# A change to a kernel

A Trainium2 kernel in raw Bass. Each change is traced through the code before it is run; then its result is given, and at the end why.

## The inputs

From the reference program:

~~~python
D_MODEL = 2048
BATCH = 1
SEQ = 256
DEPTH = 2
GRID_W = 64
CTX_LEN = 256
N_MIXERS = 2
N_SSD = (DEPTH + 1) // 2
N_MLA = DEPTH // 2
SSD_EXPAND = 2
D_INNER = SSD_EXPAND * D_MODEL
SSD_HEAD_DIM = 64
SSD_HEADS = D_INNER // SSD_HEAD_DIM
SSD_GROUPS = 8
SSD_STATE = 128
SSD_CONV = 5
SSD_CHUNK = 128
SSD_GN = SSD_GROUPS * SSD_STATE
CONV_CH = D_INNER + 2 * SSD_GN
SSD_IN = 2 * D_INNER + 2 * SSD_GN + 2 * SSD_HEADS
DT_MIN = 1e-3
DT_MAX = 1e-1
MLA_HEADS = 16
Q_RANK = 512
KV_RANK = 512
QK_NOPE = 128
QK_ROPE = 64
V_DIM = 128
MLA_GATE = MLA_HEADS * V_DIM
MLA_IN = Q_RANK + KV_RANK + QK_ROPE + MLA_GATE
ATTN_BLOCK = 128
ROPE_BASE = 10000.0
ALPHA = (2 * DEPTH) ** 0.25
BETA = (8 * DEPTH) ** -0.25
LN_EPS = 1e-5
RMS_EPS = 1e-6
kernel_name = 'hybrid_ssd_mla_deepnorm_prefix'
_drawn_inputs = setup_inputs
def setup_inputs(seed: int = 0) -> dict:
    key = jax.random.key(seed)
    ks = iter(jax.random.split(key, 40))
    def nrm(shape, scale):
        return jax.random.normal(next(ks), shape, jnp.float32) * scale
    def unif(shape, lo, hi):
        return jax.random.uniform(next(ks), shape, jnp.float32, lo, hi)
    dt0 = jnp.exp(unif((N_SSD, 2, SSD_HEADS), math.log(DT_MIN), math.log(DT_MAX)))
    return {
        'x': nrm((BATCH, SEQ, D_MODEL), 1.0),
        'c': nrm((BATCH, D_MODEL), 1.0),
        'ctx': nrm((BATCH, CTX_LEN, D_MODEL), 1.0),
        'c_ctx': nrm((D_MODEL,), 1.0),
        'ada_w': nrm((DEPTH, D_MODEL, 3 * D_MODEL), D_MODEL ** -0.5),
        'ada_b': nrm((DEPTH, 3 * D_MODEL), 0.02),
        'ln_g': 1.0 + nrm((DEPTH, D_MODEL), 0.05),
        'ln_b': nrm((DEPTH, D_MODEL), 0.02),
        'ssd_w_in': nrm((N_SSD, D_MODEL, SSD_IN), D_MODEL ** -0.5),
        'ssd_conv_w': nrm((N_SSD, SSD_CONV, CONV_CH), SSD_CONV ** -0.5),
        'ssd_conv_b': nrm((N_SSD, CONV_CH), 0.02),
        'ssd_dt_bias': dt0 + jnp.log(-jnp.expm1(-dt0)),
        'ssd_a_log': jnp.log(unif((N_SSD, 2, SSD_HEADS), 1.0, 16.0)),
        'ssd_d': 1.0 + nrm((N_SSD, SSD_HEADS), 0.1),
        'ssd_norm_w': 1.0 + nrm((N_SSD, D_INNER), 0.05),
        'ssd_w_out': nrm((N_SSD, D_INNER, D_MODEL), BETA * D_INNER ** -0.5),
        'mla_w_in': nrm((N_MLA, D_MODEL, MLA_IN), D_MODEL ** -0.5),
        'mla_q_norm': 1.0 + nrm((N_MLA, Q_RANK), 0.05),
        'mla_kv_norm': 1.0 + nrm((N_MLA, KV_RANK), 0.05),
        'mla_w_uq': nrm((N_MLA, Q_RANK, MLA_HEADS * (QK_NOPE + QK_ROPE)), Q_RANK ** -0.5),
        'mla_w_ukv': nrm((N_MLA, KV_RANK, MLA_HEADS * (QK_NOPE + V_DIM)), KV_RANK ** -0.5),
        'mla_w_o': nrm((N_MLA, MLA_GATE, D_MODEL), BETA * MLA_GATE ** -0.5),
    }
def setup_inputs(seed=0):
    import zlib
    import numpy as np
    out = dict(_drawn_inputs(seed))
    spreads = {}
    factors = {'ctx': 3.468,
     'ada_b': 5.238,
     'ssd_conv_b': 8.0,
     'ssd_d': 8.0,
     'ssd_norm_w': 5.28,
     'mla_q_norm': 8.0,
     'mla_kv_norm': 8.0}
    for name, (base, spread) in spreads.items():
        noise = np.random.default_rng([zlib.crc32(name.encode()), seed]).standard_normal(out[name].shape)
        drawn = base * np.exp(spread * noise) if base else spread * noise
        out[name] = __import__('jax').numpy.asarray(drawn.astype(out[name].dtype))
    for name, factor in factors.items():
        out[name] = (out[name] * factor).astype(out[name].dtype)
    return out
~~~

## The kernel

This version passes the check below. Parts that the changes do not touch are left out, as marked.

~~~python
from contextlib import ExitStack
import numpy as np
import concourse.bass as bass
from concourse import mybir
F32 = mybir.dt.float32
F32R = mybir.dt.float32r
ALU = mybir.AluOpType
ACT = mybir.ActivationFunctionType
AX = mybir.AxisListType
P = 128
D = 2048
KT = D // P
T = 512
TC = 256
NC = T // P
GROUPS = 8
GT = 4
HG = 8
HD = 64
TAPS = 5
RING = 4
UNIT = 1024
RANK = 512
HEADS = 16
SCALE = (128 + 64) ** -0.5
ALPHA = 4 ** 0.25
LN_EPS = 1e-5
RMS_EPS = 1e-6
SKIP = -1e30
DT_UNITS = 2
PROJ_UNITS = 20
WOUT_AT = DT_UNITS + GROUPS * PROJ_UNITS
WOUT_UNITS = 16
MLA_AT = WOUT_AT + 4 * WOUT_UNITS
GATE_UNITS = 32
LATENT_UNITS = 18
HEAD_AT = MLA_AT + GATE_UNITS + LATENT_UNITS
HEAD_UNITS = 7
WO_AT = HEAD_AT + 4 * HEAD_UNITS
WO_UNITS = 8
UNITS = WO_AT + 4 * WO_UNITS
SPLIT_AHEAD = 3
ADA0 = 32
ADA_TILES = 96
ADA0_RING = 6
ADA_PER_GROUP = 8
CONV_AT = 0
NORM_AT = CONV_AT + GROUPS * 36
ADA0_AT = NORM_AT + 32
ADAL_AT = ADA0_AT + 32
LNG_AT = ADAL_AT + 64
LNB_AT = LNG_AT + 16
QN_AT = LNB_AT + 16
KVN_AT = QN_AT + 4
COND_AT = KVN_AT + 4
PARS = COND_AT + 32
DT_ROW, WST_ROW, ECS_ROW, ETOT_ROW, NCS_ROW, A_ROW, D_ROW = 0, 8, 16, 24, 32, 40, 48
LINKS_PER_GROUP = 44
STEPS = [(0, 0), (0, 1), (0, 2), (0, 3), (1, 1), (1, 0), (1, 3), (1, 2)]
READS_STATE = [n for n in range(8) if n not in (0, 4)]
MAKES_STATE = [n for n in range(8) if n not in (3, 7)]
SUM_BANK = [3, 6]
X_BANK = [6, 7, 4, 5]
class Step:
    def __init__(self, eng, sem):
        self.eng, self.sem, self.base, self.n = eng, sem, 0, 0
    def link(self, ins):
        self.n += 1
        ins.then_inc(self.sem, 1)
        self.eng.wait_ge(self.sem, self.base + self.n)
    def enter(self, i, start, per):
        self.base, self.n = i * per + start, 0
    def leave(self, turns, start, per):
        assert self.n == per, f"{self.n} links in a turn"
        self.base, self.n = start + turns * per, 0
def program(nc, hbm):
    with ExitStack() as ctx:
        def sem(name):
            return ctx.enter_context(nc.semaphore(name))
        place = [-(-nc.sbuf_base // 32) * 32]
        def sb(name, shape, dtype=F32):
            t = nc.alloc_sbuf_tensor_at(name, [P] + shape, dtype, offset=place[0])
            place[0] += int(np.prod(shape)) * 4
            place[0] = -(-place[0] // 32) * 32
            assert place[0] <= nc.sbuf_usable_end, (name, place[0])
            return t
# ... lines 87 to 100 left out
        ub = sb("ub", [KT, 2])
        stat = sb("stat", [64])
        region_u = place[0]
        u_hi = sb("u_hi", [KT, T], F32R)
# ... lines 105 to 172 left out
        ps = ctx.enter_context(nc.psum_tensor("ps", [P, 8, T], F32))
# ... lines 174 to 179 left out
        hi_ready, lo_ready, w_used = sem("hi_ready"), sem("lo_ready"), sem("w_used")
# ... lines 181 to 188 left out
        pads_clear, tile_full, tile_evac, pad_ready = (
            sem("pads_clear"), sem("tile_full"), sem("tile_evac"), sem("pad_ready"))
# ... lines 191 to 211 left out
        g1_full, g1_taken = sem("g1_full"), sem("g1_taken")
        gt_full, gt_taken = sem("gt_full"), sem("gt_taken")
        lat_full, lat_taken, sq_ready, sq_used = (
            sem("lat_full"), sem("lat_taken"), sem("sq_ready"), sem("sq_used"))
# ... lines 216 to 223 left out
        pt_full, pt_ready, o_full, o_taken, ogh_ready, ogl_ready = (
            sem("pt_full"), sem("pt_ready"), sem("o_full"), sem("o_taken"),
            sem("ogh_ready"), sem("ogl_ready"))
        out_taken, rows1_loaded, fvar_ready, froot_ready, out_ready, stored = (
            sem("out_taken"), sem("rows1_loaded"), sem("fvar_ready"), sem("froot_ready"),
            sem("out_ready"), sem("stored"))
        dve_step, act_step = sem("dve_step"), sem("act_step")
        block = ctx.enter_context(nc.Block())
        @block.sync
        def _(sp):
            def load_unit(s, slot, first=False):
                if not first:
                    sp.wait_ge(lo_ready, s - RING + 1)
                sp.dma_start(raw[:, slot, :], hbm["stream"][s]).then_inc(raw_loaded[slot], 16)
# ... lines 238 to 249 left out
            for s in range(RING):
                load_unit(s, s, first=True)
            sp.wait_ge(u_ready, KT)
            sp.dma_start(y[:, 0, 0:128], hbm["dt_bias"].to_broadcast([P, 128])).then_inc(rows_loaded, 16)
# ... lines 254 to 256 left out
                load_unit(s, s % RING)
            def load_ada(g, t):
                for half in range(2):
                    if t:
                        sp.wait_ge(ada_used, g * 2 * ADA_PER_GROUP + (2 * t + half - 1))
                    elif not isinstance(g, int) or g > 0:
                        sp.wait_ge(ada_used, g * 2 * ADA_PER_GROUP)
                    sp.dma_start(ada[:, half], hbm["ada"][g * ADA_PER_GROUP + (ADA0 + t)][
                        :, half * 8:half * 8 + 8, :]).then_inc(ada_loaded[half], 16)
            def load_group(g, proj):
                for j in range(PROJ_UNITS):
                    if proj:
                        load_unit(DT_UNITS + PROJ_UNITS * (g + 1) + j, (DT_UNITS + j) % RING)
                    if j == 1:
                        load_ada(g, 0)
                    elif j % 2 == 0 and j >= 8:
                        load_ada(g, j // 2 - 3)
                load_ada(g, ADA_PER_GROUP - 1)
            with sp.Fori(0, GROUPS - 1) as i:
                load_group(i, True)
            for s in range(WOUT_AT, WOUT_AT + RING):
                load_unit(s, s % RING)
            load_group(GROUPS - 1, False)
            sp.wait_ge(w_used, WOUT_AT)
            for g in range(GROUPS):
                if g >= GROUPS - 1:
                    sp.wait_ge(y_spilled, 16 * GROUPS)
                elif g == 0:
                    sp.wait_ge(y_spilled, 16 * (GROUPS - 1))
                sp.dma_start(y_all[:, g * GT:g * GT + GT, :], hbm["y"][g]).then_inc(y_loaded, 16)
            sp.wait_ge(y_normed, GROUPS)
            sp.wait_ge(ada_taken, GROUPS)
            for n, rows in enumerate((r_c, r_x)):
                sp.dma_start(rows[:], hbm["x_tm"][2 * n:2 * n + 2].rearrange("c p n -> p c n")).then_inc(
                    res_loaded, 16)
            with sp.Fori(0, 2) as i:
                for b in range(2):
                    for u in range(WOUT_UNITS):
# ... lines 295 to 299 left out
            sp.dma_start(trig[:], hbm["trig"]).then_inc(trig_loaded, 16)
            with sp.Fori(0, (UNITS - MLA_AT - RING) // RING - 1) as i:
                for q in range(RING):
                    load_unit(i * RING + (MLA_AT + RING + q), (MLA_AT + q) % RING)
# ... lines 304 to 313 left out
        def _(pool):
            with pool.Fori(0, UNITS // RING) as i:
                for q in range(RING):
                    pool.wait_ge(hi_ready, i * RING + q + 1)
                    nc.gpsimd.tensor_tensor(w_lo[:, q], raw[:, q], w_hi[:, q].bitcast(F32),
                                            ALU.subtract).then_inc(lo_ready, 1)
        @block.scalar
        def _(act):
            step = Step(act, act_step)
            def split_high(s, slot, turn=None, first=False):
                act.wait_ge(raw_loaded[slot], 16 * turn)
                if not first:
                    act.wait_ge(w_used, s - RING + 1)
                nc.scalar.activation(w_hi[:, slot], raw[:, slot], ACT.Copy).then_inc(hi_ready, 1)
            def split_at(base, off, n):
                s = base + off
                split_high(s if n is None else n * RING + s, s % RING,
                           turn=(s // RING + 1) if n is None else n + (s // RING + 1),
                           first=n is None and s < RING)
            act.wait_ge(par_loaded, 16)
            nc.scalar.activation(cond[:], par[:, COND_AT:COND_AT + 32].rearrange("p (k v) -> p k v", v=2),
# ... lines 335 to 346 left out
            def evac_tile(g, t):
                act.wait_ge(w_used, DT_UNITS + PROJ_UNITS * g + 2 * t + 2)
                if not (isinstance(g, int) and g == 0 and t < 2):
                    act.wait_ge(conv_done, 6 * g + t - 1)
                else:
                    act.wait_ge(pads_clear, 1)
                nc.scalar.activation(pad[:, t % 2, :, 2:2 + TC],
                                     ps[:, t % 4].rearrange("p (s n) -> p s n", s=2),
                                     ACT.Copy).then_inc(tile_evac, 1)
            def silu_tiles(g):
                for t in range(6):
                    act.wait_ge(conv_done, 6 * g + t + 1)
                    nc.scalar.activation(xbc[:, t], xbc[:, t], ACT.Silu).then_inc(silu_done, 1)
            def silu_z(g):
                for c in range(NC):
                    act.wait_ge(w_used, DT_UNITS + PROJ_UNITS * (g + 1))
                    nc.scalar.activation(sz[:, c], ps[:, c], ACT.Silu).then_inc(tile_evac, 1)
            for j in range(PROJ_UNITS):
                split_at(DT_UNITS, j + SPLIT_AHEAD, None)
                if j % 2 == 0 and 2 <= j < 14:
                    evac_tile(0, j // 2 - 1)
                if j == 5:
# ... lines 369 to 373 left out
            silu_z(0)
            def group(g, proj):
                for j in range(PROJ_UNITS):
                    if proj:
                        s = DT_UNITS + PROJ_UNITS + j + SPLIT_AHEAD
                        act.wait_ge(raw_loaded[s % RING], 16 * (s // RING + 1) + g * 16 * (PROJ_UNITS // RING))
                        act.wait_ge(w_used, g * PROJ_UNITS + (s - RING + 1))
                        nc.scalar.activation(w_hi[:, s % RING], raw[:, s % RING], ACT.Copy).then_inc(hi_ready, 1)
                        if j % 2 == 0 and 2 <= j < 14:
                            evac_tile(g + 1, j // 2 - 1)
                    if j == 1:
                        for c in range(NC):
                            act.wait_ge(xt_full, NC * g + c + 1)
                            act.wait_ge(gated, NC * g)
                            nc.scalar.activation(xtok[:, c], ps[:, X_BANK[c]], ACT.Copy).then_inc(xtok_ready, 1)
                    if j == 2:
                        act.wait_ge(bt_full, g + 1)
                        act.wait_ge(st_full, 6 * g)
                        nc.scalar.activation(btok[:].rearrange("p c n -> p (c n)"), ps[:, 6], ACT.Copy).then_inc(btok_ready, 1)
                    if 2 <= j < 18:
                        h = j - 2
                        d, c = STEPS[h // 2]
                        act.wait_ge(seg_full, 16 * g + h + 1)
                        act.wait_ge(slice_ready, g + 1)
                        act.wait_ge(yd_full, 16 * g + max(h - 1, 0))
                        for a in range(4):
                            hd = h % 2 * 4 + a
                            ins = nc.scalar.activation(em[:, h % 2, a], ps[:, 4, a * P:a * P + P], ACT.Exp,
                                                       bias=gt[:, NCS_ROW + 2 * c + d, hd:hd + 1])
                        ins.then_inc(decay_ready, 1)
                    if j in (13, 15, 17, 19):
                        m = (j - 13) // 2
                        c = STEPS[4 + m][1]
                        act.wait_ge(gated, NC * g + m + 1)
                        nc.scalar.activation(sz[:, c], y[:, c], ACT.Square,
                                             accum_out=stat[:, c:c + 1]).then_inc(sq_done, 1)
                act.wait_ge(var_ready, g + 1)
                nc.scalar.activation(stat[:, 8:12], stat[:, 4:8], ACT.Sqrt).then_inc(root_ready, 1)
                if proj:
                    silu_tiles(g + 1)
                    silu_z(g + 1)
                for k in range(GT):
                    act.wait_ge(yt_full, GT * g + k + 1)
                    act.wait_ge(y_spilled, 16 * g)
                    nc.scalar.activation(y_t[:, k], ps[:, 4 + k], ACT.Copy,
                                         scale=normg[:, k:k + 1]).then_inc(yt_evac, 1)
                act.wait_ge(yt_evac, GT * g + GT)
                act.dma_start(hbm["y"][g], y_t[:]).then_inc(y_spilled, 16)
            with act.Fori(0, GROUPS - 1) as i:
                group(i, True)
            group(GROUPS - 1, False)
            act.wait_ge(y_spilled, 16 * GROUPS)
            for b in range(4):
                act.wait_ge(g0_full, b + 1)
                nc.scalar.activation(gate0[:, 0, b * T:b * T + T], ps[:, b], ACT.Copy).then_inc(g0_taken_act, 1)
            def y_high(q_next, kt, slot):
                nc.scalar.activation(yr_hi[:, slot], y_all[:, kt:kt + 2], ACT.Copy).then_inc(yhi_ready, 1)
            act.wait_ge(y_loaded, 16 * GROUPS)
            y_high(0, 0, 0)
            with act.Fori(0, 2) as i:
                for b in range(2):
                    for u in range(WOUT_UNITS):
                        s = WOUT_AT + b * WOUT_UNITS + u + SPLIT_AHEAD
                        split_high(i * 2 * WOUT_UNITS + s, s % RING, turn=i * (2 * WOUT_UNITS // RING) + (s // RING + 1))
                        y_high(None, 2 * ((u + 1) % WOUT_UNITS), (u + 1) % 2)
            act.wait_ge(lnvar_ready, 1)
            nc.scalar.activation(stat[:, 20:24], stat[:, 16:20], ACT.Sqrt).then_inc(lnroot_ready, 1)
            for k in range(KT):
                act.wait_ge(utmp_ready, KT + k + 1)
                nc.scalar.activation(u_hi[:, k], utmp1[:, k % 2], ACT.Copy).then_inc(uhi_ready, 1)
            with act.Fori(0, 4) as i:
                for t in range(4):
                    for half in range(2):
# ... lines 447 to 449 left out
                    nc.scalar.activation(gates[:, bass.ds(i * 4 + t, 1), :].rearrange("p a n -> p (a n)"),
                                         ps[:, t, 0:TC], ACT.Silu).then_inc(gt_taken, 1)
            lat = MLA_AT + GATE_UNITS
            for j in range(LATENT_UNITS):
# ... lines 454 to 480 left out
            for b in range(4):
# ... lines 482 to 496 left out
                def exp_scores(n):
                    m = 8 * b + n
                    act.wait_ge(max_ready, m + 1)
                    if m >= 2:
                        act.wait_ge(pt_full, m - 1)
                    nc.scalar.activation(prob[:, n % 2], ps[:, 4 + n % 2], ACT.Exp, bias=stat[:, 32 + n:33 + n],
                                         scale=SCALE, accum_out=stat[:, 40 + n:41 + n]).then_inc(p_ready, 1)
                def gated_high(hh):
                    act.wait_ge(o_taken, 4 * b + hh + 1)
                    nc.scalar.activation(og_hi[:, 4 * b + hh], sq[:, hh % 2, 0:TC], ACT.Copy).then_inc(ogh_ready, 1)
                for n in range(8):
                    exp_scores(n)
                    if n % 2 == 1 and n >= 3:
                        gated_high(n // 2 - 1)
                gated_high(3)
            with act.Fori(0, 3) as i:
                for u in range(WO_UNITS):
                    s = WO_AT + u + SPLIT_AHEAD
# ... lines 515 to 517 left out
            act.wait_ge(fvar_ready, 1)
            nc.scalar.activation(stat[:, 28:30], stat[:, 24:26], ACT.Sqrt).then_inc(froot_ready, 1)
        @block.vector
        def _(dve):
            step = Step(dve, dve_step)
            link = step.link
            vec = nc.vector
            dve.wait_ge(const_loaded, 48)
# ... lines 526 to 529 left out
            link(vec.tensor_copy(skip[:].rearrange("p a b -> p (a b)"), utmp0[:, 0, 256:512]))
            vec.memset(stat[:], 0.0).then_inc(consts_ready, 1)
            dve.wait_ge(ada0_used, ADA0)
            link(vec.tensor_tensor(mod0[:], ps[:, 7, 0:64].rearrange("p (t v) -> p t v", v=2),
                                   par[:, ADA0_AT:ADA0_AT + 32].unsqueeze(2).to_broadcast([P, 32, 2]), ALU.add))
            link(vec.tensor_scalar(mod0[:, 16:32], mod0[:, 16:32], 1.0, None, ALU.add))
            def modulate(n, k, dst, src, scale, shift):
                if n >= 2:
                    dve.wait_ge(u_ready, n - 1)
                for s in range(2):
                    ins = vec.tensor_scalar(dst[:, s * TC:s * TC + TC], src[:, s * TC:s * TC + TC],
                                            scale[:, s:s + 1], shift[:, s:s + 1], ALU.mult, ALU.add)
                    if s == 0:
                        link(ins)
                return ins.then_inc(utmp_ready, 1)
            def low_u(n, k, src):
                dve.wait_ge(uhi_ready, n + 1)
                vec.tensor_tensor(u_lo[:, k], src, u_hi[:, k].bitcast(F32), ALU.subtract).then_inc(u_ready, 1)
# ... lines 548 to 587 left out
            def conv_weights(g_next):
                if isinstance(g_next, int):
                    src = par[:, CONV_AT + 36 * g_next:CONV_AT + 36 * g_next + 36]
                else:
                    src = par[:, bass.ds(g_next * 36 + CONV_AT, 36)]
                link(vec.tensor_copy(convg[:], src))
            def conv(g, t):
                out = xbc[:, t].rearrange("p (s n) -> p s n", s=2)
                dve.wait_ge(tile_evac, 10 * g + t + 1)
                if not (isinstance(g, int) and g == 0):
                    dve.wait_ge(xt_full, NC * g)
                    dve.wait_ge(bt_full, g)
# ... lines 600 to 610 left out
            for t in range(6):
                conv(0, t)
            def group(g, proj):
                if isinstance(g, int):
                    src = tab[:, :, g * HG:g * HG + HG]
                    nsrc = par[:, NORM_AT + GT * g:NORM_AT + GT * g + GT]
# ... lines 617 to 635 left out
                def scaled_x(n):
                    d, c = STEPS[n]
                    dve.wait_ge(xtok_ready, NC * g + NC)
                    dve.wait_ge(yd_full, 16 * g + 2 * n)
                    vec.tensor_tensor(heads(xdt[:]), heads(xtok[:, c]), per_head(DT_ROW + 2 * c + d),
                                      ALU.mult).then_inc(xdt_ready, 1)
                    if n in MAKES_STATE:
                        dve.wait_ge(st_full, 6 * g + len([m for m in MAKES_STATE if m < n]))
                        vec.tensor_tensor(heads(xw[:]), heads(xtok[:, c]), per_head(WST_ROW + 2 * c + d),
                                          ALU.mult).then_inc(xw_ready, 1)
                def masked(h):
                    c = STEPS[h // 2][1]
                    dve.wait_ge(decay_ready, 16 * g + h + 1)
                    vec.tensor_tensor(em[:, h % 2], em[:, h % 2], cbs[:, c].unsqueeze(1).to_broadcast([P, 4, P]),
                                      ALU.mult).then_inc(m_ready, 1)
                dve.wait_ge(cbs_ready, g + 1)
                scaled_x(0)
                for n in range(8):
# ... lines 654 to 679 left out
                    if n < 7:
                        scaled_x(n + 1)
                    if proj and 1 <= n < 7:
                        conv(g + 1, n - 1)
                dve.wait_ge(ada_used, g * 2 * ADA_PER_GROUP + 2 * ADA_PER_GROUP)
                if isinstance(g, int):
                    dst = modl[:, ADA_PER_GROUP * g:ADA_PER_GROUP * (g + 1), :]
                    bias = par[:, ADAL_AT + ADA_PER_GROUP * g:ADAL_AT + ADA_PER_GROUP * (g + 1)]
                else:
                    dst = modl[:, bass.ds(g * ADA_PER_GROUP, ADA_PER_GROUP), :]
                    bias = par[:, bass.ds(g * ADA_PER_GROUP + ADAL_AT, ADA_PER_GROUP)]
                vec.tensor_tensor(dst, ps[:, 5, 0:16].rearrange("p (t v) -> p t v", v=2),
                                  bias.unsqueeze(2).to_broadcast([P, ADA_PER_GROUP, 2]),
                                  ALU.add).then_inc(ada_taken, 1)
                dve.wait_ge(sq_done, NC * g + NC)
                vec.tensor_scalar(stat[:, 4:8], stat[:, 0:4], 1.0 / T, RMS_EPS, ALU.mult,
                                  ALU.add).then_inc(var_ready, 1)
                dve.wait_ge(root_ready, g + 1)
                link(vec.reciprocal(stat[:, 12:16], stat[:, 8:12]))
                for c in range(NC):
                    ins = vec.tensor_scalar(y[:, c], y[:, c], stat[:, 12 + c:13 + c], None, ALU.mult)
                ins.then_inc(y_normed, 1)
            start = step.base + step.n
            with dve.Fori(0, GROUPS - 1) as i:
                step.enter(i, start, LINKS_PER_GROUP)
                group(i, True)
            step.leave(GROUPS - 1, start, LINKS_PER_GROUP)
            group(GROUPS - 1, False)
            dve.wait_ge(y_spilled, 16 * GROUPS)
            for b in range(4):
                dve.wait_ge(g0_full, 4 + b + 1)
                vec.tensor_copy(gate0[:, 1, b * T:b * T + T], ps[:, 4 + b]).then_inc(g0_taken, 1)
            dve.wait_ge(g0_taken, 4)
            dve.wait_ge(g0_taken_act, 4)
            vec.memset(wtmp[:, 0], 0.0).then_inc(wo_taken, 2 * NC)
            def y_low(q_next, kt, slot):
                dve.wait_ge(yhi_ready, q_next)
                vec.tensor_tensor(yr_lo[:, slot], y_all[:, kt:kt + 2], yr_hi[:, slot].bitcast(F32),
                                  ALU.subtract).then_inc(ylo_ready, 1)
            y_low(1, 0, 0)
            start = step.base + step.n
            with dve.Fori(0, 2) as i:
                step.enter(i, start, 2 * NC)
                for b in range(2):
                    for u in range(WOUT_UNITS):
                        y_low(i * 2 * WOUT_UNITS + (b * WOUT_UNITS + u + 2), 2 * ((u + 1) % WOUT_UNITS), (u + 1) % 2)
                    dve.wait_ge(res_loaded, 32)
                    for c in range(NC):
# ... lines 728 to 731 left out
                        vec.scalar_tensor_tensor(out=rows, in0=rows, scalar=ALPHA, in1=wtmp[:, c % 2],
                                                 op0=ALU.mult, op1=ALU.add).then_inc(wo_taken, 1)
            step.leave(2, start, 2 * NC)
            def normalise(rows, n, var_sem, root_sem, at):
                for c in range(n):
                    for q in range(4):
                        ins = vec.bn_stats(bn[:, c, 6 * q:6 * q + 6], rows[c][:, q * T:q * T + T])
                    link(ins)
                    link(vec.bn_aggr(stat[:, 48 + 2 * c:50 + 2 * c], bn[:, c]))
                    ins = vec.tensor_scalar(stat[:, at + c:at + c + 1], stat[:, 49 + 2 * c:50 + 2 * c], LN_EPS, None, ALU.add)
                ins.then_inc(var_sem, 1)
                dve.wait_ge(root_sem, 1)
                link(vec.reciprocal(stat[:, 56:56 + n], stat[:, at + 4:at + 4 + n]))
            dve.wait_ge(wo_taken, NC * 6)
            rows = [r_c[:, 0], r_c[:, 1], r_x[:, 0], r_x[:, 1]]
            normalise(rows, 4, lnvar_ready, lnroot_ready, 16)
            for c in range(4):
                vec.tensor_scalar(rows[c], rows[c], stat[:, 48 + 2 * c:49 + 2 * c], stat[:, 56 + c:57 + c],
                                  ALU.subtract, ALU.mult).then_inc(ln_ready, 1)
            link(vec.tensor_scalar(us[:], modl[:, 32:48], 1.0, None, ALU.add))
# ... lines 752 to 794 left out
            for b in range(4):
# ... lines 796 to 808 left out
                def max_scores(n):
                    m = 8 * b + n
                    dve.wait_ge(s_full, m + 1)
                    link(vec.reduce_max(stat[:, 32 + n:33 + n], ps[:, 4 + n % 2], AX.X))
                    vec.tensor_scalar(stat[:, 32 + n:33 + n], stat[:, 32 + n:33 + n], -SCALE, None,
                                      ALU.mult).then_inc(max_ready, 1)
                def scale_probs(n):
                    m = 8 * b + n
                    dve.wait_ge(p_ready, m + 1)
                    link(vec.reciprocal(stat[:, 40 + n:41 + n], stat[:, 40 + n:41 + n]))
                    vec.tensor_scalar(prob[:, n % 2], prob[:, n % 2], stat[:, 40 + n:41 + n], None,
                                      ALU.mult).then_inc(p_scaled, 1)
                def take_transposed(n):
                    m = 8 * b + n
                    dve.wait_ge(pt_full, m + 1)
                    if n % 2 == 0 and m >= 2:
                        dve.wait_ge(o_full, m // 2)
                    vec.tensor_copy(prob_t[:, :, n % 2 * P:n % 2 * P + P],
                                    ps[:, 6].rearrange("p (k q) -> p k q", k=4)).then_inc(pt_ready, 1)
                def gate_output(hh):
                    hd = 4 * b + hh
                    dve.wait_ge(o_full, hd + 1)
                    if hd >= 2:
                        dve.wait_ge(ogl_ready, hd - 1)
                    vec.tensor_tensor(sq[:, hh % 2, 0:TC], ps[:, 7, 0:TC], gates[:, hd], ALU.mult).then_inc(o_taken, 1)
                    dve.wait_ge(ogh_ready, hd + 1)
                    vec.tensor_tensor(og_lo[:, hd], sq[:, hh % 2, 0:TC], og_hi[:, hd].bitcast(F32),
                                      ALU.subtract).then_inc(ogl_ready, 1)
                max_scores(0)
                for n in range(8):
                    if n < 7:
                        max_scores(n + 1)
                    scale_probs(n)
                    take_transposed(n)
                    if n % 2 == 1 and n >= 3:
                        gate_output(n // 2 - 1)
                gate_output(3)
            dve.wait_ge(g1_taken, 4)
            dve.wait_ge(x1_ready, 1)
            vec.memset(stat[:, 63:64], 0.0).then_inc(out_taken, 2)
            for nb in range(4):
                for c in range(2):
                    dve.wait_ge(w_used, WO_AT + WO_UNITS * (nb + 1))
                    cols = slice(nb * T, nb * T + T)
                    link(vec.tensor_tensor(sq[:, c], ps[:, 2 * (nb % 2) + c], gate1[:, cols], ALU.mult))
                    ins = vec.scalar_tensor_tensor(out=r_x[:, c, cols], in0=r_x[:, c, cols], scalar=ALPHA,
                                                   in1=sq[:, c], op0=ALU.mult, op1=ALU.add)
                    ins.then_inc(out_taken, 1)
            dve.wait_ge(out_taken, 10)
            normalise([r_x[:, 0], r_x[:, 1]], 2, fvar_ready, froot_ready, 24)
            dve.wait_ge(rows1_loaded, 32)
            for c in range(2):
                link(vec.tensor_scalar(r_x[:, c], r_x[:, c], stat[:, 48 + 2 * c:49 + 2 * c],
                                       stat[:, 56 + c:57 + c], ALU.subtract, ALU.mult))
                link(vec.tensor_tensor(r_x[:, c], r_x[:, c], rows1[:, 0], ALU.mult))
                vec.tensor_tensor(r_x[:, c], r_x[:, c], rows1[:, 1], ALU.add).then_inc(out_ready, 1)
        @block.tensor
        def _(pe):
            mm = nc.tensor.matmul
            def product(out, lhs, rhs, first, last):
                mm(out, lhs[0], rhs[0], start=first, stop=False)
                mm(out, lhs[0], rhs[1], start=False, stop=False)
                return mm(out, lhs[1], rhs[0], start=False, stop=last)
            def weights(slot, cols):
                view = lambda w: w[:, slot].rearrange("p (k n) -> p k n", n=cols)
                return view(w_hi), view(w_lo)
            pe.wait_ge(cond_ready, 1)
# ... lines 876 to 881 left out
            pe.wait_ge(u_ready, KT)
            for half in range(2):
                pe.wait_ge(lo_ready, half + 1)
                w = weights(half, P)
                for c in range(NC):
                    cols = slice(c * P, c * P + P)
                    for k in range(8):
                        kt = half * 8 + k
                        ins = product(ps[:, c, 0:P], (u_hi[:, kt, cols], u_lo[:, kt, cols]),
                                      (w[0][:, k], w[1][:, k]), kt == 0, kt == KT - 1)
                ins.then_inc(w_used, 1)
            def project(g, j):
                pe.wait_ge(lo_ready, PROJ_UNITS * g + (DT_UNITS + j + 1))
                slot = (DT_UNITS + j) % RING
                if j < 12:
                    t, half = divmod(j, 2)
                    w = weights(slot, P)
                    if half == 0:
                        if isinstance(g, int) and t < 4:
                            pe.wait_ge(dt_abs, 1)
                        else:
                            pe.wait_ge(tile_evac, 10 * g + max(t - 3, 0))
                    for k in range(8):
                        kt = half * 8 + k
                        ins = product(ps[:, t % 4], (w[0][:, k], w[1][:, k]), (u_hi[:, kt], u_lo[:, kt]),
                                      kt == 0, kt == KT - 1)
                else:
                    u = j - 12
                    w = weights(slot, T)
                    if u == 0:
                        pe.wait_ge(tile_evac, 10 * g + 6)
                    for c in range(NC):
                        for k in range(2):
                            kt = 2 * u + k
                            cols = slice(c * P, c * P + P)
                            ins = product(ps[:, c], (u_hi[:, kt, cols], u_lo[:, kt, cols]),
                                          (w[0][:, k], w[1][:, k]), kt == 0, kt == KT - 1)
                ins.then_inc(w_used, 1)
            for j in range(PROJ_UNITS):
                project(0, j)
                if j == 3:
# ... lines 923 to 926 left out
                    for d in range(2):
                        mm(out[:, :, d], tri[:, d].bitcast(F32), rows[:, :, d], start=True, stop=True)
                    mm(ps[:, 6], ones[:], tab[:, A_ROW:A_ROW + 8].rearrange("p r h -> p (r h)"),
                       start=True, stop=True).then_inc(cs_full, 1)
            def scan(g, j):
                if j == 1:
# ... lines 933 to 940 left out
                if j == 2:
# ... lines 942 to 946 left out
                    for c in range(NC):
                        ins = mm(ps[:, 7, c * P:c * P + P], xbc[:, 4, c * P:c * P + P],
                                 xbc[:, 5, c * P:c * P + P], start=True, stop=True)
                    ins.then_inc(cb_full, 1)
                if 3 <= j < 19:
# ... lines 952 to 958 left out
                    for a in range(4):
                        hd = 4 * half + a
                        ins = mm(ps[:, 6, hd * HD:hd * HD + HD], em[:, half, a], xdt[:, hd * HD:hd * HD + HD],
                                 start=True, stop=True)
                    ins.then_inc(yd_full, 1)
                    if half == 0 and n in READS_STATE:
                        c = STEPS[n][1]
                        pe.wait_ge(state_ready, 6 * g + len([m for m in MAKES_STATE if m < n]))
                        mm(ps[:, 7], ccur[:, c * P:c * P + P], state[:], start=True, stop=True).then_inc(yo_full, 1)
                    if half == 1 and n in MAKES_STATE:
                        c = STEPS[n][1]
                        if n == 0:
                            pe.wait_ge(cbs_ready, g + 1)
                        pe.wait_ge(yo_taken, 6 * g + len([m for m in READS_STATE if m <= n]))
                        pe.wait_ge(xw_ready, 6 * g + MAKES_STATE.index(n) + 1)
                        mm(ps[:, 7], btok[:, c], xw[:], start=True, stop=True).then_inc(st_full, 1)
                if 2 <= j < 18:
                    h = j - 2
# ... lines 977 to 981 left out
                    for a in range(4):
                        hd = h % 2 * 4 + a
                        out = ps[:, 4, a * P:a * P + P]
                        for n, part in enumerate((a_hi, a_lo)):
                            mm(out, part[:, 2 * c + d, hd:hd + 1].to_broadcast([P, P]), tri[:, d],
                               start=(n == 0), stop=False)
                        ins = mm(out, ident_r[:], skip[:, d], start=False, stop=True)
                    ins.then_inc(seg_full, 1)
                if j % 2 == 1 and 3 <= j < 3 + 2 * ADA_PER_GROUP:
                    t = (j - 3) // 2
                    if t == 0:
                        pe.wait_ge(xtok_ready, NC * g + NC)
                    for half in range(2):
                        pe.wait_ge(ada_loaded[half], g * 16 * ADA_PER_GROUP + 16 * (t + 1))
                        for k in range(8):
                            kt = half * 8 + k
                            ins = mm(ps[:, 5, 2 * t:2 * t + 2], ada[:, half, k], cond[:, kt],
                                     start=(kt == 0), stop=(kt == KT - 1))
                        ins.then_inc(ada_used, 1)
            def group(g, proj):
                for j in range(PROJ_UNITS):
                    scan(g, j)
                    if proj:
                        project(g + 1, j)
                pe.wait_ge(y_normed, g + 1)
                pe.wait_ge(decay_ready, 16 * g + 16)
                pe.wait_ge(ada_taken, g + 1)
                for k in range(GT):
                    for c in range(NC):
                        ins = nc.tensor.transpose(ps[:, 4 + k, c * P:c * P + P], y[:, c, k * P:k * P + P], ident[:])
                    ins.then_inc(yt_full, 1)
            pe.wait_ge(cs_exp, 3)
            with pe.Fori(0, GROUPS - 1) as i:
                group(i, True)
            group(GROUPS - 1, False)
            pe.wait_ge(ada_taken, GROUPS)
            pe.wait_ge(yt_evac, GT * GROUPS)
            pe.wait_ge(tile_evac, 10 * GROUPS)
            for s in range(2):
                for t in range(KT):
                    ins = mm(ps[:, 4 * s + t // 4, t % 4 * P:t % 4 * P + P],
                             modl[:, t, s:s + 1].to_broadcast([P, P]), ident[:], start=True, stop=True)
                    if t % 4 == 3:
                        ins.then_inc(g0_full, 1)
            with pe.Fori(0, 2) as i:
                for b in range(2):
                    pe.wait_ge(wo_taken, i * 2 * NC + (b + 1) * NC)
                    for u in range(WOUT_UNITS):
                        at = b * WOUT_UNITS + u
                        pe.wait_ge(ylo_ready, i * 2 * WOUT_UNITS + (at + 1))
                        pe.wait_ge(lo_ready, i * 2 * WOUT_UNITS + (WOUT_AT + at + 1))
                        w = weights((WOUT_AT + at) % RING, T)
                        for c in range(NC):
                            cols = slice(c * P, c * P + P)
                            for k in range(2):
                                ins = product(ps[:, 4 * b + c], (yr_hi[:, u % 2, k, cols], yr_lo[:, u % 2, k, cols]),
                                              (w[0][:, k], w[1][:, k]), u == 0 and k == 0,
                                              u == WOUT_UNITS - 1 and k == 1)
                        ins.then_inc(w_used, 1)
            pe.wait_ge(ln_ready, 4)
            for k in range(KT):
                if k >= 4:
                    pe.wait_ge(utmp_ready, KT + k - 3)
                for c in range(NC):
                    ins = nc.tensor.transpose(ps[:, k % 4, c * P:c * P + P],
                                              (r_c, r_x)[c // 2][:, c % 2, k * P:k * P + P], ident[:])
                ins.then_inc(rt_full, 1)
            for t in range(KT):
                ins = mm(ps[:, 4 + t // 4, t % 4 * P:t % 4 * P + P],
                         modl[:, 48 + t, 1:2].to_broadcast([P, P]), ident[:], start=True, stop=True)
                if t % 4 == 3:
                    ins.then_inc(g1_full, 1)
            pe.wait_ge(u_ready, 2 * KT)
            with pe.Fori(0, 4) as i:
                pe.wait_ge(gt_taken, i * 4)
                for t in range(4):
                    for half in range(2):
                        s = MLA_AT + 2 * t + half
                        pe.wait_ge(lo_ready, i * 8 + (s + 1))
                        w = weights(s % RING, P)
                        for k in range(8):
                            kt = half * 8 + k
                            ins = product(ps[:, t, 0:TC], (w[0][:, k], w[1][:, k]),
                                          (u_hi[:, kt, TC:T], u_lo[:, kt, TC:T]), kt == 0, kt == KT - 1)
                        ins.then_inc(w_used, 1)
            def sum_squares(t):
                m, q = divmod(t, 4)
                n = (TC, T)[m]
                pe.wait_ge(sq_ready, t + 1)
                mm(ps[:, SUM_BANK[m], 0:n], ones[:], sq[:, t % 2, 0:n], start=(q == 0), stop=(q == 3)).then_inc(sq_used, 1)
            pe.wait_ge(g1_taken, 4)
            pe.wait_ge(gt_taken, HEADS)
            for j in range(LATENT_UNITS):
                t, half = divmod(j, 2)
                s = MLA_AT + GATE_UNITS + j
                pe.wait_ge(lo_ready, s + 1)
                if t == 7 and half == 0:
                    pe.wait_ge(msv_ready, 1)
                if t == 8 and half == 0:
                    pe.wait_ge(sq_ready, 1)
                w = weights(s % RING, P)
                lo = TC if t < 4 else 0
                out = ps[:, 4 + t, 0:TC] if t < 4 else ps[:, t - 4] if t < 8 else ps[:, 4]
                for k in range(8):
# ... lines 1086 to 1088 left out
                ins.then_inc(w_used, 1)
                if half == 1 and t >= 1:
                    sum_squares(t - 1)
            pe.wait_ge(lat_taken, 9)
            mm(ps[:, 7, 0:TC], rot[:], kr[:, TC:T], start=True, stop=True).then_inc(krot_full, 1)
            for b in range(4):
                at = HEAD_AT + HEAD_UNITS * b
                for j in range(HEAD_UNITS):
# ... lines 1097 to 1128 left out
                    if j == 4:
                        pe.wait_ge(hq_dve, 3 * b + 1)
                        pe.wait_ge(o_taken, 4 * b)
                        if b == 0:
                            pe.wait_ge(kr_ready, 1)
                        mm(ps[:, 7], rot[:], qr[:].rearrange("p a n -> p (a n)"), start=True,
                           stop=True).then_inc(qrot_full, 1)
                def scores(n):
                    hh, qt = divmod(n, 2)
                    if n == 0:
                        pe.wait_ge(hq_act, 8 * b + 6)
                        pe.wait_ge(qr_ready, b + 1)
                    pe.wait_ge(p_ready, 8 * b + max(n - 1, 0))
                    q = slice(qt * P, qt * P + P)
                    half = slice(64 * (hh % 2), 64 * (hh % 2) + 64)
                    mm(ps[:, 4 + n % 2], qn[:, hh, q], kn[:, hh], start=True, stop=False)
                    mm(ps[:, 4 + n % 2], qr[half, hh // 2, q], kr[half, :], start=False, stop=True).then_inc(s_full, 1)
                def transpose_probs(n):
                    pe.wait_ge(p_scaled, 8 * b + n + 1)
                    pe.wait_ge(pt_ready, 8 * b + n)
                    for c in range(NC):
                        ins = nc.tensor.transpose(ps[:, 6, c * P:c * P + P], prob[:, n % 2, c * P:c * P + P], ident[:])
                    ins.then_inc(pt_full, 1)
                def head_output(hh):
                    pe.wait_ge(pt_ready, 8 * b + 2 * hh + 2)
                    pe.wait_ge(o_taken, 4 * b + hh)
                    pe.wait_ge(hq_act, 8 * b + 8)
                    pe.wait_ge(hq_dve, 3 * b + 3)
                    for c in range(NC):
                        ins = mm(ps[:, 7, 0:TC], v[:, c, hh * P:hh * P + P], prob_t[:, c], start=(c == 0), stop=(c == 3))
                    ins.then_inc(o_full, 1)
                scores(0)
                for n in range(8):
                    if n < 7:
                        scores(n + 1)
                    transpose_probs(n)
                    if n % 2 == 1:
                        head_output(n // 2)
            pe.wait_ge(ogl_ready, HEADS)
            with pe.Fori(0, 2) as i:
                for b in range(2):
                    pe.wait_ge(out_taken, i * 4 + 2 * b)
                    for u in range(WO_UNITS):
                        s = WO_AT + b * WO_UNITS + u
                        pe.wait_ge(lo_ready, i * 2 * WO_UNITS + (s + 1))
                        w = weights(s % RING, T)
                        for c in range(2):
                            cols = slice(c * P, c * P + P)
                            for k in range(2):
                                kt = 2 * u + k
                                ins = product(ps[:, 2 * b + c], (og_hi[:, kt, cols], og_lo[:, kt, cols]),
                                              (w[0][:, k], w[1][:, k]), kt == 0, kt == KT - 1)
                        ins.then_inc(w_used, 1)
def _constants():
    eye = np.eye(P, dtype=np.float32)
    rot = np.zeros((P, P), np.float32)
    even = np.arange(0, P, 2)
    rot[even + 1, even] = -1.0
    rot[even, even + 1] = 1.0
    forward = np.triu(np.ones((P, P), np.float32))
# ... lines 1189 to 1199 left out
def _stationary(w, cols, k_per_unit):
    k, n = w.shape
    w = w.reshape(k // (P * k_per_unit), k_per_unit, P, n // cols, cols)
    return w.transpose(3, 0, 2, 1, 4).reshape(-1, P, k_per_unit * cols)
def _layout(inp):
    def a(name):
        return np.asarray(inp[name])
    w_in = a("ssd_w_in")[0]
    inner, state_at = 4096, 2 * 4096
    units = [_stationary(w_in[:, 10240:10368], P, 8)]
    for g in range(GROUPS):
        x = w_in[:, inner + g * T:inner + (g + 1) * T]
        bm = w_in[:, state_at + g * P:state_at + (g + 1) * P]
# ... lines 1213 to 1232 left out
    def tiles(vec):
        return vec.reshape(-1, P).T
    conv_w, conv_b = a("ssd_conv_w")[0], a("ssd_conv_b")[0]
    par = []
    for g in range(GROUPS):
        cols = np.concatenate([np.arange(g * T, (g + 1) * T), inner + np.arange(g * P, (g + 1) * P),
                               inner + 1024 + np.arange(g * P, (g + 1) * P)])
# ... lines 1240 to 1253 left out
def kernel(**inputs):
    import concourse.bacc as bacc
    from concourse.bass_utils import run_bass_kernel_spmd
    nc = bacc.Bacc("TRN2", target_bir_lowering=False, num_devices=1)
    arrays = {f"in_{k}": np.ascontiguousarray(v) for k, v in _layout(inputs).items()}
    hbm = {k[3:]: nc.dram_tensor(k, v.shape, F32, kind="ExternalInput").ap() for k, v in arrays.items()}
    hbm["y"] = nc.dram_tensor("inner_rows", (GROUPS, P, GT, T), F32, kind="Internal").ap()
    hbm["out"] = nc.dram_tensor("out", (1, TC, D), F32, kind="ExternalOutput").ap()
    program(nc, hbm)
    r = run_bass_kernel_spmd(nc, [arrays], core_ids=[0])
    return r.results[0]["out"]
~~~

## The check

Each version is built for the chip and then run in the instruction-level simulator with its race detector on. The run must end, and the outputs must be finite and agree with the reference within bounds. A version can fail by a data race, a semaphore race, a deadlock, NaN or inf, wrong values, a read of memory that it has not written, or a refusal by the build. The simulator fills memory that was never written with NaN and refuses most reads of bytes that still belong to an earlier tile. The race detector takes semaphore waits and drains, with what follows from them, as order. Queue order serves between TensorE's matmuls and transposes, except in the row-tile case below; on another engine it does not order a compute instruction's write after an earlier compute instruction's read, whatever the distance. It also counts as data races, when nothing orders them, two engines on one PSUM bank and 32-partition quadrant, reads included; two matmuls from different row tiles of one tiling mode into one bank and quadrant; and two Pool instructions in which different Q7 cores both read or both write the same 16 partitions, the cores being counted from each operand's start partition. A wait on an engine's compute instruction covers its earlier compute instructions. Most reads of SBUF or PSUM bytes last written under another tensor's name are refused, padding included.

## Change 1, to the kernel above

~~~diff
--- before.py
+++ after.py
@@ -272,7 +272,8 @@
                     elif j % 2 == 0 and j >= 8:
                         load_ada(g, j // 2 - 3)
                 load_ada(g, ADA_PER_GROUP - 1)
-            with sp.Fori(0, GROUPS - 1) as i:
+            load_group(0, True)
+            with sp.Fori(1, GROUPS - 1) as i:
                 load_group(i, True)
             for s in range(WOUT_AT, WOUT_AT + RING):
                 load_unit(s, s % RING)
@@ -419,7 +420,8 @@
                                          scale=normg[:, k:k + 1]).then_inc(yt_evac, 1)
                 act.wait_ge(yt_evac, GT * g + GT)
                 act.dma_start(hbm["y"][g], y_t[:]).then_inc(y_spilled, 16)
-            with act.Fori(0, GROUPS - 1) as i:
+            group(0, True)
+            with act.Fori(1, GROUPS - 1) as i:
                 group(i, True)
             group(GROUPS - 1, False)
             act.wait_ge(y_spilled, 16 * GROUPS)
@@ -699,11 +701,12 @@
                 for c in range(NC):
                     ins = vec.tensor_scalar(y[:, c], y[:, c], stat[:, 12 + c:13 + c], None, ALU.mult)
                 ins.then_inc(y_normed, 1)
+            group(0, True)
             start = step.base + step.n
-            with dve.Fori(0, GROUPS - 1) as i:
-                step.enter(i, start, LINKS_PER_GROUP)
+            with dve.Fori(1, GROUPS - 1) as i:
+                step.enter(i - 1, start, LINKS_PER_GROUP)
                 group(i, True)
-            step.leave(GROUPS - 1, start, LINKS_PER_GROUP)
+            step.leave(GROUPS - 2, start, LINKS_PER_GROUP)
             group(GROUPS - 1, False)
             dve.wait_ge(y_spilled, 16 * GROUPS)
             for b in range(4):
@@ -845,7 +848,7 @@
                 gate_output(3)
             dve.wait_ge(g1_taken, 4)
             dve.wait_ge(x1_ready, 1)
-            vec.memset(stat[:, 63:64], 0.0).then_inc(out_taken, 2)
+            vec.memset(stat[:, 63:64], 0.0).then_inc(out_taken, 4)
             for nb in range(4):
                 for c in range(2):
                     dve.wait_ge(w_used, WO_AT + WO_UNITS * (nb + 1))
@@ -854,7 +857,7 @@
                     ins = vec.scalar_tensor_tensor(out=r_x[:, c, cols], in0=r_x[:, c, cols], scalar=ALPHA,
                                                    in1=sq[:, c], op0=ALU.mult, op1=ALU.add)
                     ins.then_inc(out_taken, 1)
-            dve.wait_ge(out_taken, 10)
+            dve.wait_ge(out_taken, 12)
             normalise([r_x[:, 0], r_x[:, 1]], 2, fvar_ready, froot_ready, 24)
             dve.wait_ge(rows1_loaded, 32)
             for c in range(2):
@@ -1011,7 +1014,8 @@
                         ins = nc.tensor.transpose(ps[:, 4 + k, c * P:c * P + P], y[:, c, k * P:k * P + P], ident[:])
                     ins.then_inc(yt_full, 1)
             pe.wait_ge(cs_exp, 3)
-            with pe.Fori(0, GROUPS - 1) as i:
+            group(0, True)
+            with pe.Fori(1, GROUPS - 1) as i:
                 group(i, True)
             group(GROUPS - 1, False)
             pe.wait_ge(ada_taken, GROUPS)
@@ -1053,8 +1057,9 @@
                     ins.then_inc(g1_full, 1)
             pe.wait_ge(u_ready, 2 * KT)
             with pe.Fori(0, 4) as i:
-                pe.wait_ge(gt_taken, i * 4)
                 for t in range(4):
+                    if t == 2:
+                        pe.wait_ge(gt_taken, i * 4 + 1)
                     for half in range(2):
                         s = MLA_AT + 2 * t + half
                         pe.wait_ge(lo_ready, i * 8 + (s + 1))
@@ -1064,6 +1069,7 @@
                             ins = product(ps[:, t, 0:TC], (w[0][:, k], w[1][:, k]),
                                           (u_hi[:, kt, TC:T], u_lo[:, kt, TC:T]), kt == 0, kt == KT - 1)
                         ins.then_inc(w_used, 1)
+                pe.wait_ge(gt_taken, i * 4 + 2)
             def sum_squares(t):
                 m, q = divmod(t, 4)
                 n = (TC, T)[m]
@@ -1167,7 +1173,7 @@
             pe.wait_ge(ogl_ready, HEADS)
             with pe.Fori(0, 2) as i:
                 for b in range(2):
-                    pe.wait_ge(out_taken, i * 4 + 2 * b)
+                    pe.wait_ge(out_taken, i * 4 + (2 * b + 2))
                     for u in range(WO_UNITS):
                         s = WO_AT + b * WO_UNITS + u
                         pe.wait_ge(lo_ready, i * 2 * WO_UNITS + (s + 1))
~~~

### Trace

1. The hunks, in the diff's order.
   - SP: `load_group(0, True)` is peeled and the loop becomes `Fori(1, GROUPS - 1)`. It touches raw, ada, `raw_loaded`, `ada_loaded`.
   - ACT: `group(0, True)` is peeled. It touches w_hi, pad, xbc, sz, `tile_evac`, `y_spilled` and banks 0-7.
   - DVE: `group(0, True)` is peeled, with `step.enter(i - 1, ...)` and `step.leave(GROUPS - 2, ...)`. It touches `dve_step`.
   - DVE: the stat memset raises `out_taken` by 4 instead of 2, and the final wait becomes 12.
   - PE: `group(0, True)` is peeled. It touches banks 0-7.
   - PE gate loop: the wait `gt_taken >= i*4` is replaced by `i*4 + 1` at t == 2 and `i*4 + 2` at the end of the trip. Banks 0-3.
   - PE output loop: the wait becomes `out_taken >= i*4 + (2*b + 2)`.

2. SP peel. Does an integer g = 0 change a wait? In `load_ada(0, 0)` both branches are skipped. With the loop variable at 0 the wait was `ada_used >= 0`, which orders nothing either. For t = 1 the wait is `2*t + half - 1` = 1, then 2, as before. `load_unit(DT_UNITS + PROJ_UNITS * 1 + j, ...)` gives s = 22..41, the same slots. Loop trips 1..6 plus the peeled 0 and the trailing 7 make eight groups, so the loads are unchanged.

3. ACT peel. `evac_tile(1, t)` tests `isinstance(g, int) and g == 0`. Here g is 1, so it takes `act.wait_ge(conv_done, 6 * g + t - 1)`, that is 5 for t = 0, as the loop did. `silu_tiles(1)` and `silu_z(1)` have no type test. The split waits `16 * (s // RING + 1)` and `s - RING + 1` come out with g = 0. ACT keeps its order.

4. DVE peel and step counts. `group(0, True)` runs on top of the prologue's base, with n growing. `start` is read after it. Trip i = 1 enters with base `0 * 44 + start`; trip 6 enters with `5 * 44 + start`; `leave` sets `start + 6 * 44`, for six trips. The assertion n == 44 sees the last traced loop body. The integer branches of `src`, `nsrc`, `dst` and `bias` name the same columns for g = 0. `conv(1, t)` fails the `g == 0` test and keeps its waits on `xt_full` and `bt_full`. Parts of conv and group are left out and are not guessed at. The printed counts agree.

5. PE peel. Which helper sees an integer it did not see before? `group(0, True)` calls `project(g + 1, j)` with g + 1 = 1, a Python int. Inside:
   `if isinstance(g, int) and t < 4: pe.wait_ge(dt_abs, 1)`
   `else: pe.wait_ge(tile_evac, 10 * g + max(t - 3, 0))`.
   Before the change g + 1 was a loop expression in trip 0, so the else branch waited for `tile_evac >= 10`. Now tiles t = 0..3 of group 1 take the first branch, and `dt_abs >= 1` was already waited for by `project(0, 0)`. The wait on `tile_evac >= 10` is gone for banks 0-3.

6. What does that wait protect? `project(0, 12..19)` writes z into `ps[:, c]`, banks 0-3. ACT then runs `silu_z(0)`: `act.wait_ge(w_used, DT_UNITS + PROJ_UNITS * (g + 1))` = 22, then `nc.scalar.activation(sz[:, c], ps[:, c], ACT.Silu).then_inc(tile_evac, 1)`. The `tile_evac` values are 6 after the six x/B/C tiles and 10 after the four z reads. The new first write is `project(1, 0)`, product into `ps[:, 0]` with `kt == 0` starting the group.

7. Does another wait on PE order `project(1, 0)` after those reads? Between `project(0, 19)` and it stand `pe.wait_ge(cs_exp, 3)`, `scan(0, 0)` and `lo_ready`.
   - `scan(g, 0)`: its printed branches begin at j == 1; j == 0 meets none of them.
   - `lo_ready >= 20 * 1 + 2 + 0 + 1 = 23` needs unit 22. ACT splits it in the prologue at j = 17 (2 + 17 + 3 = 22), before `silu_z(0)`. The prologue even splits units 23 and 24, at j = 18 and 19. Pool waits only for `hi_ready`. Nothing here follows a z read.
   - `cs_exp`: its increments are on left-out lines. PE makes `cs_full` after `project(0, 3)`, and no line is left out on ACT between `silu_z(0)` and the peeled group. No printed line puts a `cs_exp` increment after the z reads.
   
   So nothing shown orders the write behind the reads.

8. The timing by hand: PE completes `project(0, 19)`, making `w_used` 22. ACT may now begin reading bank 0. PE, with `lo_ready` at 23 available, goes straight on to write bank 0 over all 128 partitions. The `silu_z` read of bank 0 is released by the same event that PE passes in its own queue. The Trainium skill's PSUM page says that a TensorE write and a ScalarE read in one bank and quadrant at once is a collision which the hardware does not arbitrate. Even without overlap in time, the pair is an unordered write after read on the same words, and z of group 0 can be overwritten. `project(1, 2)` on bank 1, `project(1, 4)` on bank 2 and `project(1, 6)` on bank 3 also lose their own wait. The first pair is enough.

9. Do later groups suffer? Trips 1..6 pass an expression, so `tile_evac >= 10 * g` returns, and `group(7, False)` never projects. Tiles t = 4 and 5 of group 1 still wait for 11 and 12. The defect is limited to t = 0..3 of group 1.

10. Gate loop. Trip i, t = 0 and 1 write banks 0 and 1. The previous trip's closing wait gave `gt_taken >= 4(i-1) + 2`, so its reads of banks 0 and 1 are done. At t == 2 the wait `4i + 1` exceeds 4i, so banks 2 and 3 of trip i-1 are taken. With i = 3 the values are 13 and 14. Could it hang? Take t = 0 needs units 0 and 1 of the trip, and PE has issued four units before waiting; take t = 1 needs four of the eight issued. ACT's own waits there are partly left out. The loop is sound as printed, and `gt_taken >= HEADS` closes it.

11. Output loop. The memset gives 4 and each nb adds 2. PE waits are 2, 4, 6, 8: nb = 0 and 1 need the memset, nb = 2 needs 4 + 2 (nb = 0 taken, banks 0-1), nb = 3 needs 4 + 4 (nb = 1 taken, banks 2-3). The final value is 4 + 8 = 12, which matches the DVE wait. The memset needs `g1_taken` 4, which PE already awaited, and `x1_ready`, whose increment is left out. The printed arithmetic closes.

12. Weighing. The loop arithmetic, step counts, `gt_taken` and `out_taken` hold. The peel on PE turns `project(1, t < 4)` into the branch written for group 0 and drops the wait for `silu_z(0)`. That missing order does not depend on the schedule, and it is met early, at the first matmul of group 1. Overwritten z values would be a later sign of the same fault. The forecast is a data race on PSUM bank 0 between PE's matmul and ACT's Silu read.

Verdict before the run: it fails with a data race (chance of passing: 4 in 100).

### Result

The version failed with a data race.

~~~text
PsumBankConflict: PSUM bank conflict (core 0): Activation READ(ps) and the earlier PE WRITE(ps) both use PSUM bank 0, partitions 0-31, and nothing orders them: the earlier instruction is PE instruction #1190 and engine Activation is only synchronized with PE instructions through #1187.
Prior Instruction I-6288 :  PE Matmult out=[dt.float32@ps_set:[[4096, 128], [1, 512]]] in=[dt.float32r@u_hi_65_set:[[8192, 128], [1, 512]], dt.float32r@w_lo_51_set+2048:[[4096, 128], [1, 128]]] start_tensor_calc=False stop_tensor_calc=False tile_size=(128, 128) tile_position=(0, 0) 
Current Instruction I-1197 : ACT Activation wait:S[w_used]>=22 out=[dt.float32@sz_71_set:[[2048, 128], [1, 512]]] in=[dt.float32@ps_set:[[4096, 128], [1, 512]], 0, 1, 0] func=ActivationFunctionType.Silu  update:S[tile_evac]++1
~~~

## Trying a fix

Steps 5 to 8 found this: the PE write from `w_lo` slot 2 into bank 0 (#1190) belongs to `project(1, 0)`; the Activation read waiting for `w_used` 22 is `silu_z(0)`'s first. The branch must be limited to group 0, restoring `tile_evac >= 10`.

~~~diff
--- before.py
+++ after.py
@@ -901,5 +901,5 @@
                     w = weights(slot, P)
                     if half == 0:
-                        if isinstance(g, int) and t < 4:
+                        if isinstance(g, int) and g == 0 and t < 4:
                             pe.wait_ge(dt_abs, 1)
                         else:
~~~

Group 1 now waits for `tile_evac` 10 before banks 0 to 3, which covers all four Silu reads. Those need only `w_used` 22 and earlier convolution work, so no cycle arises; group 0 keeps `dt_abs`. The other printed integer tests choose equivalent slices or already test zero. A second fault could hide in the gate loop's new waits or in left-out lines, but the recounted values 4i + 1, 4i + 2 and 2 to 12 close. Chance of passing: 88 in 100.

The patched version passed the check.

The pass confirms that `g == 0` closes the race and that the peels, gate waits and `out_taken` counts hold together under the check; no run tested those hunks alone, and the patched version was not run on a chip. The patch cures the fault: PE again waits for the four z reads before group 1's first tile. It adds no order that the original kernel lacked and gives up no part of the change.

## Why change 1 failed

The rule comes from the check and the message: PE and ACT may not use one PSUM bank and quadrant unordered. In the original kernel `g + 1` was a loop expression, no Python int, so the else branch made PE wait for `tile_evac` at 10, after all four z reads.

A chip can be harmed: the PSUM page of the Trainium skill says that a TensorE write beside a ScalarE read there is an unarbitrated collision giving wrong reads, and z can be overwritten anyway (not run).

The trace in hindsight. The forecast was right, with the right cause. Step 5 decided it by asking which helper sees a new integer; steps 6 to 8 found the pair on bank 0. Step 7 rested on left-out `cs_exp` increments; the message settles that doubt, since nothing orders the pair. Steps 4, 10 and 11 rested partly on left-out lines of conv, group, ACT's gate waits and `x1_ready`; the patched version keeps those edits and passes the check. Step 9 put the defect too wide, and step 8's count of lost waits does not make four races. Tiles 2 and 3 lost their wait on `tile_evac`, but `project(1, 4)` waits for `lo_ready` 27. That needs unit 26, which ACT splits at j = 1 of its group, after all four z reads, so banks 2 and 3 stay ordered. Of the two others, the write to bank 0 is unordered, and for bank 1 the left-out lines of `scan(0, 2)` could still hold a wait. The trace named no second fault, and none showed.

To carry over. When a loop's first trip is peeled with a Python integer, evaluate every `isinstance(g, int)` test in the helpers it calls, including those called with `g + 1`, and check that no wait which a later access still needs is dropped, such as one on a PSUM bank's readers.
